# A change to a kernel

A Trainium2 kernel in raw Bass. Each change is traced through the code before it is run; then its result is given, and at the end why.

## The inputs

From the reference program:

~~~python
D_MODEL = 1024
BATCH = 1
SEQ = 512
DEPTH = 2
N_MIX_HEADS = 16
HEAD_DIM = D_MODEL // N_MIX_HEADS
N_HEADS_DIL = 6
DILATED_PAIRS = ((128, 1), (512, 4), (2048, 16))
N_HEADS_DIFF = 4
DIFF_QK_DIM = HEAD_DIM // 2
N_HEADS_SB = 6
D_MIX = (N_HEADS_DIL + N_HEADS_DIFF + N_HEADS_SB) * HEAD_DIM
IN_SIZES = (N_HEADS_DIL * HEAD_DIM,) * 3 + (N_HEADS_DIFF * 2 * DIFF_QK_DIM,) * 2 + (N_HEADS_DIFF * HEAD_DIM,) + (N_HEADS_SB * HEAD_DIM,) * 3
D_IN = sum(IN_SIZES)
D_FF = 2816
Q_BLOCK = 128
NORM_EPS = 1e-6
N_NORMS = 6
D_MIX_2 = D_MODEL
HG_WIDTH = D_MIX_2 // 2
HG_HEAD_DIM = 128
HG_HEADS = HG_WIDTH // HG_HEAD_DIM
HG_CHUNK = 64
NSA_WIDTH = D_MIX_2 - HG_WIDTH
NSA_HEAD_DIM = 64
NSA_HEADS = NSA_WIDTH // NSA_HEAD_DIM
NSA_KV_GROUPS = 2
NSA_HPG = NSA_HEADS // NSA_KV_GROUPS
CMP_BLOCK = 32
CMP_STRIDE = 16
CMP_HIDDEN = 128
SLC_BLOCK = 64
SLC_TOPK = 16
SLC_LOCAL = 2
WINDOW = 512
Q_BLOCK_2 = 64
N_BUCKETS = 32
MAX_DISTANCE = 128
ALPHA = (2.0 * DEPTH) ** 0.25
def setup_inputs(seed=0):
    out = dict(first_inputs(seed))
    for name, value in second_inputs(seed + 1).items():
        if name != "x":
            out[name + "_2"] = value
    return out
def setup_inputs(seed=0):
    import zlib
    import numpy as np
    out = dict(_drawn_inputs(seed))
    spreads = {}
    factors = {'diff_subln_gain': 3.321,
     'hg_lb_param_2': 4.544,
     'hg_norm_w_2': 8.0,
     'cmp_pos_k_2': 64.0,
     'cmp_pos_v_2': 47.011,
     'rel_bias_2': 8.0}
    for name, (base, spread) in spreads.items():
        noise = np.random.default_rng([zlib.crc32(name.encode()), seed]).standard_normal(out[name].shape)
        drawn = base * np.exp(spread * noise) if base else spread * noise
        out[name] = __import__('jax').numpy.asarray(drawn.astype(out[name].dtype))
    for name, factor in factors.items():
        out[name] = (out[name] * factor).astype(out[name].dtype)
    return out
~~~

## The kernel

This version passes the check below. Parts that the changes do not touch are left out, as marked.

~~~python
from contextlib import ExitStack
import math
import numpy as np
import concourse.bass as bass
from concourse import mybir
F32 = mybir.dt.float32
F32R = mybir.dt.float32r
BF16 = mybir.dt.bfloat16
ALU = mybir.AluOpType
ACT = mybir.ActivationFunctionType
AX_X = mybir.AxisListType.X
P = 128
S = 512
NT = S // P
D = 1024
KD = D // P
FF = 2816
KF = FF // P
DEPTH = 2
NSLOT = 2
WIDE = KD * P
# ... lines 22 to 24 left out
EPS_RMS = 1e-6
# ... lines 26 to 29 left out
DH = 64
QA, KA, QB, KB, QC, KC = 0, 3, 6, 8, 10, 13
HG = 4
NSA = 8
LEVELS = 7
CMP_END = 31
NCMP = 31
VG = 280
VG_ROWS = (2, 2, 2, 2)
class Layout:
    def __init__(self, tensor, width):
        self.tensor, self.width, self.at = tensor, width, 0
# ... lines 42 to 48 left out
def build(nc, t):
    ctx = ExitStack()
    with ctx:
        bank = [ctx.enter_context(nc.psum_tensor(f"bank{i}", [P, 512], F32)) for i in range(8)]
        base = -(-nc.sbuf_base // 64) * 64
        def at(name, floats, shape, dt=F32):
# ... lines 55 to 59 left out
        hH = at("hH", 8192, [P, KD, S], F32R)
        hL = at("hL", 12288, [P, KD, S], F32R)
# ... lines 62 to 66 left out
        mats = at("mats", 26112, [P, 7, P])
        matsb = at("matsb", 27008, [P, 2, P], BF16)
        M = 27136
        guH = at("guH", M, [P, KF, S], F32R)
# ... lines 71 to 74 left out
        MW = ((nc.sbuf_usable_end - base) // 4 - M - S) // 16 * 16
# ... lines 76 to 79 left out
        mix = at("mix", M, [P, MW])
        projT = mix[:, 0:16 * S].rearrange("p (c s) -> p c s", c=16)
        nsem = {}
        def sem(name):
            nsem[name] = ctx.enter_context(nc.semaphore(name))
            return nsem[name]
# ... lines 86 to 88 left out
        slots_done = sem("slots_done")
# ... lines 90 to 94 left out
        h_hi = sem("h_hi")
        gsteps = sem("gsteps")
# ... lines 97 to 102 stand in the diff
        ln_ready = sem("ln_ready")
        rs_ready = sem("rs_ready")
# ... lines 105 to 107 left out
        par_in = sem("par_in")
# ... lines 109 to 114 left out
        tp_free = sem("tp_free")
# ... lines 116 to 125 left out
        o_taken = sem("o_taken")
# ... lines 127 to 143 left out
        c_hid = sem("c_hid")
        c_act = sem("c_act")
        c_out = sem("c_out")
        c_done = sem("c_done")
# ... lines 148 to 155 left out
        k_back = sem("k_back")
        suf_ready = sem("suf_ready")
        suf_exp = sem("suf_exp")
# ... lines 159 to 167 left out
        st_ready = sem("st_ready")
        ho_ready = sem("ho_ready")
        hsq = sem("hsq")
        hsum = sem("hsum")
        hrs = sem("hrs")
        hout = sem("hout")
        hmix = sem("hmix")
        silu_g = sem("silu_g")
        gate_ready = sem("gate_ready")
        sc = Layout(work, 3072)
        sq = sc.take(2 * S).rearrange("p (b s) -> p b s", b=2)
        lnv = sc.take(S)
        rs = sc.take(S)
        tmp = sc.take(2 * S).rearrange("p (b s) -> p b s", b=2)
# ... lines 182 to 184 left out
        NEG1, MEAN, HEAD_MEAN, NEG_FROM, IDENT, AFTER, MASK = range(7)
        onesD, blk64, negL, ident, negones = (mats[:, i, :] for i in (MEAN, HEAD_MEAN, NEG_FROM, IDENT, NEG1))
        def slot_sem(eng, n, i=0, per=0):
            eng.wait_ge(slot_in[n % NSLOT], i * (16 * per // NSLOT) + 16 * (n // NSLOT + 1))
        def landed(eng, n, i=0, per=0):
            eng.wait_ge(w_lo, i * per + (n + 1))
# ... lines 191 to 195 left out
        def product(eng, out, n, c0, c1, hi, lo, first, last, per=0):
            a, b = (v[:, c0:c1] for v in parts_of(n, per))
            eng.matmul(out, a, hi, start=first, stop=False)
            eng.matmul(out, a, lo, start=False, stop=False)
            return eng.matmul(out, b, hi, start=False, stop=last)
        def load(eng, n, src, width, i=0, per=0):
# ... lines 202 to 204 left out
        def stream(eng, layer, arr, first, count, n0, width):
            def src(k):
                return arr[bass.ds(layer, 1), bass.ds(k, 1), :, 0:width].rearrange("a b p n -> (a b p) n")
            loops = count // NSLOT
            if loops:
                with eng.Fori(0, loops) as i:
                    for k in range(NSLOT):
                        load(eng, n0 + k, src(i * NSLOT + (first + k)), width, i, NSLOT)
            for k in range(loops * NSLOT, count):
                load(eng, n0 + k, src(first + k), width)
# ... lines 215 to 220 left out
        def hi(eng, n, width=WIDE, i=0, per=0):
            if n >= total_slots[0]:
                return
            slot_sem(eng, n, i, per)
            if per or (n >= NSLOT and n not in spares):
                eng.wait_ge(slots_done, i * per + (n - NSLOT + 1))
            eng.activation(parts_of(n, per)[0][:, 0:width], ring[:, n % NSLOT, 0:width], ACT.Copy).then_inc(w_hi, 1)
        def lo(eng, n, width=WIDE, i=0, per=0):
            if n >= total_slots[0]:
                return
            eng.wait_ge(w_hi, i * per + (n + 1))
            h, l = parts_of(n, per)
            eng.tensor_tensor(l[:, 0:width], ring[:, n % NSLOT, 0:width], h[:, 0:width],
                              ALU.subtract).then_inc(w_lo, 1)
        total_slots = [3]
        widths = []
        def width(n):
            return widths[n] if n < len(widths) else WIDE
        def los(eng, a, b):
            for n in range(a, b):
                lo(eng, n, width(n))
        def add_squares(eng, r, m, i=0, per=0):
# ... lines 243 to 261 left out
        def pe_stat_in(eng, p, columns=False):
# ... lines 263 to 268 left out
        def act_root(eng, q, eps, on=6):
# ... lines 270 to 306 left out
        def dve_post(eng, q, n, g, h0=None, gains=None, b=None):
# ... lines 308 to 316 left out
        def pair_of(eng, n, h0, banks=(0, 2)):
# ... lines 318 to 325 left out
        def pe_ffn(eng, c, n0, h0, free, stat=None):
# ... lines 327 to 375 left out
        def act_y(eng, r, n1, per_tile, m, i=0, per=0):
# ... lines 377 to 379 left out
        def dve_y(eng, r, m, i=0, per=0):
# ... lines 381 to 389 left out
        def act_silu(eng, c, n0, stat=None):
# ... lines 391 to 470 left out
        T_BANKS = (0, 2)
        V_BANKS = ((3, 4, 5, 6), (7, 4, 5, 6))
        def pe_proj_T(eng, n0, a, z, banks, h0=None, stat=None):
            j = a
            if h0 is not None:
                pair_of(eng, n0, h0, banks[0:2])
                j = a + 2
            for j in range(j, z):
                if j >= len(banks):
                    eng.wait_ge(tp_free, j - len(banks) + 1)
                n = n0 + j - a
                landed(eng, n)
                for kc in range(KD):
                    mm = product(eng, bank[banks[j % len(banks)]][:, :], n, kc * P, (kc + 1) * P,
                                 hH[:, kc, :], hL[:, kc, :], kc == 0, kc == KD - 1)
                mm.then_inc(slots_done, 1)
                if stat is not None and j == 2:
                    pe_stat_in(eng, stat, columns=True)
        def dve_proj_T(eng, n0, scales):
            for j, f in enumerate(scales):
# ... lines 491 to 506 stand in the diff
        def pe_proj_N(eng, n0, banks, w=512, per=(2, 2, 2, 2), taken=None):
            kc = 0
            for s, count in enumerate(per):
                n = n0 + s
                landed(eng, n)
                for k in range(count):
                    a, b = (v[:, k * w:(k + 1) * w] for v in parts_of(n))
                    for tile in range(NT):
                        out = bank[banks[tile]][:, 0:w]
                        if taken and kc == 0:
                            eng.wait_ge(vp_free, taken[tile])
                        x, y = (v[:, kc, tile * P:(tile + 1) * P] for v in (hH, hL))
                        eng.matmul(out, x, a, start=(kc == 0), stop=False)
                        eng.matmul(out, x, b, start=False, stop=False)
                        mm = eng.matmul(out, y, a, start=False, stop=(kc == KD - 1))
                    kc += 1
                mm.then_inc(slots_done, 1)
        def dve_proj_N(eng, n0, banks, dst, w=512, slots=4, scale=None):
            eng.wait_ge(slots_done, n0 + slots)
            for b in range(NT):
                if scale is None:
                    eng.tensor_copy(dst[:, b, :], bank[banks[b]][:, 0:w]).then_inc(vp_free, 1)
                else:
                    eng.tensor_scalar(dst[:, b, :], bank[banks[b]][:, 0:w], scale[:, b:b + 1], None,
                                      ALU.mult).then_inc(vp_free, 1)
        V1 = yT[:, :, :].rearrange("p c s -> p (c s)").rearrange("p (b n) -> p b n", b=NT)
        sc = Layout(mix, MW)
        sc.take(16 * S)
        tab1 = sc.take(10 * S).rearrange("p (h s) -> p h s", h=10)
        PR = 12
# ... lines 537 to 554 left out
        for u, (pair, i) in enumerate(units):
            first_map.append(len(maps))
            maps += [(u, g, w) for w in range(1 if pair < DIL // 2 else 2) for g in range(2)]
        TURNED, HEADS_OUT = (4, 5), 7
# ... lines 559 to 600 left out
            def mean_square(n):
                eng.wait_ge(d_sq, n + 1)
                eng.matmul(bank[6][:, :], blk64, dsq, start=True, stop=True).then_inc(d_sum, 1)
# ... lines 604 to 786 left out
        def act_stick(eng):
            def first(h):
# ... lines 789 to 800 left out
                eng.activation(softp[:, h % 2, :], absz, ACT.Ln, bias=1.0).then_inc(z_ln, 1)
            def weights(h):
# ... lines 803 to 805 left out
                for a in range(NT):
                    c0, c1 = zcols(a, a * P, S)
                    t0 = triangle(a)
                    eng.activation(wts[:, h % 2, t0:t0 + c1 - c0], zb(h, a)[:, c0:c1], ACT.Exp).then_inc(z_w, 1)
            def take(pair):
                eng.wait_ge(z_pv, 2 * pair + 2)
                eng.activation(hH[:, 5 + pair, :], bank[7][:, :], ACT.Copy).then_inc(o_hi, 1)
            first(0)
            for h in range(SB):
                if h + 1 < SB:
                    first(h + 1)
                weights(h)
# ... lines 818 to 824 stand in the diff
                for kc in range(KD):
# ... lines 826 to 832 stand in the diff
        found = {"slot_in0": 32, "slot_in1": 32, "w_hi": 3, "w_lo": 3, "slots_done": 2, "h_hi": KD, "h_ready": KD,
# ... lines 834 to 855 left out
        turned, biases = (mix[:, a:a + NSA * S].rearrange("p (h s) -> p h s", h=NSA) for a in (1536, 16384))
# ... lines 857 to 928 left out
        with nc.Fori(0, DEPTH) as layer:
            with nc.Block() as block:
                @block.sync
                def _(sp):
                    sp.dma_start(small[:, 0:48], of_layer(layer, "gains1")).then_inc(par_in, 16)
                    sp.dma_start(small[:, 98:100], of_layer(layer, "subg")).then_inc(par_in, 16)
                    sp.dma_start(lam_in[:, 0:129], of_layer(layer, "lam")).then_inc(par_in, 16)
                    sp.dma_start(gnext, of_layer(layer, "gnext")).then_inc(par_in, 16)
# ... lines 937 to 939 left out
                    sp.wait_ge(slots_done, n_in)
# ... lines 941 to 947 left out
                def _(pe):
# ... lines 949 to 952 left out
                    pe_proj_N(pe, n_in + 16, V_BANKS[0])
                    pe_proj_N(pe, n_in + 20, V_BANKS[1], taken=(1, 2, 3, 4))
# ... lines 955 to 961 stand in the diff
                    pair_of(pe, n_next, 24)
                @block.scalar
                def _(act):
                    act_ffn(act, 0, 0, n_ffn0, 0)
                    act.wait_ge(par_in, 64)
# ... lines 967 to 969 left out
                    act.activation(rlog, bank[7][:, 0:NT], ACT.Ln, bias=EPS_RMS).then_inc(r_steps, 1)
                    act.wait_ge(r_steps, 1)
                    act.activation(rcol, rlog, ACT.Exp, scale=-0.5).then_inc(r_steps, 1)
                    act_hi(act, n_in + 4, 22)
                    act.wait_ge(seq, 4)
                    act.activation(lamtmp[:, 2:4], lamtmp[:, 0:2], ACT.Exp).then_inc(par_ready, 1)
# ... lines 976 to 1034 left out
        HQ, HGT, NQ, KCM, VCM, KSL, KWI = 0, 4, 8, 12, 13, 14, 15
        yflat = yT[:, :, :].rearrange("p c s -> p (c s)")
        sc = Layout(mix, MW)
        sc.take(16 * S)
        forget_at = sc.at
# ... lines 1040 to 1045 stand in the diff
        posk, posv, w2k, w2v = par[:, 0:32], par[:, 32:64], par[:, 64:128], par[:, 128:192]
        gwcol = par[:, 192:193]
# ... lines 1048 to 1056 left out
        winK = sc.take(32 * NCMP).rearrange("p (i n) -> p i n", i=16)
        winV = sc.take(32 * NCMP).rearrange("p (i n) -> p i n", i=16)
        w1k = yflat[:, 0:2048].rearrange("p (i n) -> p i n", i=16)
        w1v = yflat[:, 2048:4096].rearrange("p (i n) -> p i n", i=16)
        sc.at = both_at
        kN = sc.take(2048).rearrange("p (b n) -> p b n", b=NT)
        kT = sc.take(2048).rearrange("p (h s) -> p h s", h=HG)
# ... lines 1064 to 1068 left out
        ST = sc.take(512).rearrange("p (r s) -> p r s", r=4)
# ... lines 1070 to 1074 left out
        QI = yflat[:, 3584:4096].rearrange("p (r s) -> p r s", r=4)
        KDE = yflat[:, 2048:3584].rearrange("p (b n) -> p b n", b=3)
        def wide(v):
            return v.unsqueeze(1).broadcast_to([P, NT, 512])
# ... lines 1079 to 1086 stand in the diff
            step(eng.tensor_scalar(logB, T1[:, 1, :], flags[:, 1:2], None, ALU.mult), f_dve)
            step(eng.tensor_tensor(T1[:, 2, :], T1[:, 0, :], T1[:, 1, :], ALU.subtract), f_dve)
# ... lines 1089 to 1103 stand in the diff
        def act_forget(eng, n):
            if n in (1, 2, 4, 5, 9):
                eng.wait_ge(f_act, n)
            if n == 0:
                eng.wait_ge(f_dve, 1)
                step(eng.activation(T1[:, 1, :], T1[:, 0, :], ACT.Abs), f_act)
            elif n == 1:
                step(eng.activation(T1[:, 1, :], T1[:, 1, :], ACT.Exp, scale=-1.0), f_act)
            elif n == 2:
                step(eng.activation(T1[:, 1, :], T1[:, 1, :], ACT.Ln, bias=1.0), f_act)
            elif n == 3:
                eng.wait_ge(f_dve, 5)
                eng.wait_ge(vp_free, 4)
                step(eng.activation(T1, LF, ACT.Abs), f_act)
            elif n == 4:
                step(eng.activation(T1, T1, ACT.Exp, scale=-1.0), f_act)
            elif n == 5:
                step(eng.activation(T1, T1, ACT.Ln, bias=1.0), f_act)
            elif n == 6:
                eng.wait_ge(f_dve, 9)
                step(eng.activation(T1, T1, ACT.Abs), f_act)
            elif n == 7:
                step(eng.activation(kN, kN, ACT.Exp), f_act)
            elif n == 8:
                eng.wait_ge(f_act, 7)
# ... lines 1129 to 1137 stand in the diff
                    for odd in range(2):
                        out = dst[odd * DH:(odd + 1) * DH, :, g * NCMP:(g + 1) * NCMP]
                        for half in range(2):
                            at_pos = pos_[lo:lo + DH, 16 * half + odd:16 * half + odd + 15:2]
                            eng.tensor_tensor(out[:, 8 * half:8 * half + 8, :],
                                              src[:, odd:odd + 15:2, half:half + NCMP],
                                              at_pos.unsqueeze(2).broadcast_to([DH, 8, NCMP]),
                                              ALU.add).then_inc(win, 1)
# ... lines 1146 to 1157 stand in the diff
                           start=True, stop=True, skip_group_check=True)
            for r in range(4):
                g = r % 2
                mm = eng.matmul(bank[7][32 * r:32 * r + NCMP, 0:DH], chid[:, 1, g * NCMP:(g + 1) * NCMP], w2v,
                                start=True, stop=True, skip_group_check=True)
            mm.then_inc(c_out, 1)
        def act_compress(eng):
            eng.wait_ge(c_hid, 1)
# ... lines 1166 to 1168 left out
        def dve_compress(eng):
            eng.wait_ge(c_out, 1)
            eng.tensor_copy(kcmp[:, 0:NCMP], bank[6][:, 0:NCMP]).then_inc(c_done, 1)
# ... lines 1172 to 1196 stand in the diff
                eng.tensor_tensor(KDE[:, b, :], KDE[:, b, :], kN[:, b, :], ALU.mult).then_inc(kd_ready, 1)
        HU = HG * NT
        def pe_hgrn(eng):
            eng.wait_ge(suf_exp, 3)
            eng.wait_ge(kd_ready, 3)
            eng.wait_ge(vp_free, 8)
            def decays(u):
# ... lines 1204 to 1206 left out
                for half in range(2):
                    mm = eng.matmul(bank[half][:, :], LF[:, b, h * P:(h + 1) * P],
                                    span[:, half * 512:half * 512 + 512], start=True, stop=True)
                mm.then_inc(dec_ready, 1)
            def scores(u):
# ... lines 1212 to 1217 left out
                    eng.matmul(bank[2 + l // 4][:, (l % 4) * P:(l % 4 + 1) * P], KL[:, u % 2, l, :],
                               QR[:, u % 2, l, :], start=True, stop=True, skip_group_check=True)
# ... lines 1220 to 1229 stand in the diff
                eng.matmul(bank[7][:, 0:P], KDE[:, b, h * P:(h + 1) * P], HV[:, b, h * P:(h + 1) * P],
                           start=True, stop=True).then_inc(u_ready, 1)
            def output(u):
                h, b = divmod(u, NT)
                eng.wait_ge(a_sum, u + 1)
                if b == 0 and h >= 2:
                    eng.wait_ge(hout, h - 1)
                o = bank[4 + h % 2][:, b * P:(b + 1) * P]
                mm = eng.matmul(o, HV[:, b, h * P:(h + 1) * P], scs[:, u % 2, :], start=True,
                                stop=(b == 0), skip_group_check=True)
                if b:
                    n = 3 * h + b - 1
                    eng.wait_ge(st_ready, n + 1)
                    mm = eng.matmul(o, ST[:, n % 4, :], QI[:, u % 4, :], start=False, stop=True,
                                    skip_group_check=True)
                mm.then_inc(ho_ready, 1)
            decays(0)
            for u in range(HU + 2):
                if u < HU:
# ... lines 1249 to 1261 stand in the diff
                    eng.wait_ge(dec_ready, u + 1)
                    if u >= 2:
                        eng.wait_ge(q_dec, 2 * u - 2)
                        eng.wait_ge(k_dec, u - 1)
                        eng.wait_ge(st_ready, (u - 1) // NT * 3 + min((u - 1) % NT, 3))
                    for half in range(2):
                        eng.activation(E[:, u % 2, half * 512:half * 512 + 512], bank[half][:, :],
                                       ACT.Exp).then_inc(dec_exp, 1)
                if u >= 2 and (u - 2) % NT == NT - 1 and u - 2 < HU:
# ... lines 1271 to 1280 stand in the diff
                    eng.activation(rs, lnv, ACT.Exp, scale=-0.5).then_inc(hrs, 1)
        def dve_hgrn(eng):
            eng.wait_ge(k_back, 4)
            def queries(u):
# ... lines 1285 to 1290 left out
                    eng.wait_ge(ho_ready, u - 3)
# ... lines 1292 to 1299 stand in the diff
                        queries(u + 1)
# ... lines 1301 to 1303 left out
                    for half in range(2):
                        eng.tensor_tensor(AM[:, half * 512:half * 512 + 512], bank[2 + half][:, :],
                                          lmask[:, half * 512:half * 512 + 512], ALU.mult).then_inc(a_mask, 1)
                    if b < NT - 1:
# ... lines 1308 to 1311 left out
                        if b == 0:
                            eng.tensor_copy(ST[:, n % 4, :], bank[7][:, 0:P]).then_inc(st_ready, 1)
                        else:
                            eng.wait_ge(st_ready, n)
                            eng.scalar_tensor_tensor(ST[:, n % 4, :], ST[:, (n - 1) % 4, :],
                                                     E[:, u % 2, 1023:1024], bank[7][:, 0:P],
                                                     ALU.mult, ALU.add).then_inc(st_ready, 1)
                    eng.wait_ge(a_mask, 2 * u + 2)
                    if u >= 2:
# ... lines 1321 to 1333 stand in the diff
                eng.wait_ge(dec_exp, 2 * u + 2)
                if u >= 2:
                    eng.wait_ge(a_ready, u - 1)
                eng.tensor_tensor(KL[:, u % 2, :, :], E[:, u % 2, 0:LEVELS * P].rearrange("p (l s) -> p l s", l=LEVELS),
                                  kT[:, h, b * P:(b + 1) * P].unsqueeze(1).broadcast_to([P, LEVELS, P]),
                                  ALU.mult).then_inc(k_dec, 1)
            def gated(h, part):
                full = projT[:, HGT + h, :]
                if part == 0:
                    eng.wait_ge(hout, h + 1)
                    eng.wait_ge(silu_g, 4)
# ... lines 1345 to 1365 stand in the diff
        st3 = sc.take(64)
# ... lines 1367 to 1369 left out
        CMP, SLC, WIN = range(3)
        MADE = ((CMP, 0), (SLC, 1), (CMP, 1), (SLC, 0), (WIN, 1), (WIN, 0))
        READ = ((SLC, 1), (CMP, 0), (CMP, 1), (SLC, 0), (WIN, 1), (WIN, 0))
# ... lines 1373 to 1376 left out
        def cmp_slot(u, g):
            hp, i = divmod(u, NT)
            at = 64 * (i % 2) + 32 * g
            return pslot_c[:, hp % 2, i // 2, at:at + cw(i)]
        def score_bank(w, g, m):
            if w == CMP:
                return bank[4][:, 64 * g:64 * g + m]
# ... lines 1384 to 1390 stand in the diff
                for o, (w, g) in enumerate(MADE):
                    lo = g * DH
                    keys = (kcmp[lo:lo + DH, 0:cw(i)], projT[lo:lo + DH, KSL, 0:n], projT[lo:lo + DH, KWI, 0:n])[w]
# ... lines 1394 to 1399 left out
            def turn(u, w):
                i = u % NT
                for g in range(2):
# ... lines 1403 to 1405 left out
                    for j in range(i + 1):
                        mm = eng.transpose(bank[5 + g][:, j * P:(j + 1) * P], pslot[u % 3][:, w - 1, g, j * P:(j + 1) * P],
                                           ident)
                    mm.then_inc(p_turn, 1)
# ... lines 1410 to 1542 left out
        def dve_sum(eng, q, n1, per_tile, m, i=0, per=0):
# ... lines 1544 to 1549 left out
        def add_output(eng, q, m, i=0, per=0):
# ... lines 1551 to 1557 left out
        def pe_layer_norm(eng, q):
            eng.wait_ge(acc_steps, 8 * q + 8)
            eng.matmul(bank[6][:, :], onesD, acc, start=True, stop=True).then_inc(stat_ready, 1)
# ... lines 1561 to 1564 left out
        def dve_ln(eng, q, g, b, h0):
            eng.wait_ge(stat_ready, q + 1)
            for m in range(KD):
                eng.tensor_tensor(yT[:, m, :], yT[:, m, :], bank[6][:, :], ALU.subtract).then_inc(c_ready, 1)
            dve_post(eng, q, 8 * q, g, h0, b=b)
        def act_ln(eng, q):
            for m in range(KD):
                eng.wait_ge(c_ready, 8 * q + m + 1)
# ... lines 1573 to 1580 stand in the diff
        spares.clear()
        spares.update((2, n_ffn2 + 2, n_next2 + 2))
        widths += [WIDE] * n_vg + [c * VG for c in VG_ROWS]
        with nc.Fori(0, DEPTH) as layer:
# ... lines 1585 to 1603 stand in the diff
                    stream(sp, layer, t["w8_2"], 26, KD - 2 + A, n_out2 + 2, WIDE)
                    stream_down(sp, layer, t["down_2"], 0, n_ffn2 + A)
                    stream(sp, layer, t["next_2"], 0, 4, n_next2, WIDE)
# ... lines 1607 to 1629 stand in the diff
                    pair_of(pe, n_next2, 16)
# ... lines 1631 to 1652 stand in the diff
                        hi(act, n_out2 + m + 2)
# ... lines 1654 to 1658 left out
                    act_split(act, 8, None, False)
# ... lines 1660 to 1674 stand in the diff
                        dve_sum(dve, 0, n_out2, 1, m)
# ... lines 1676 to 1685 left out
                    add_output(dve, 1, KD - 1)
# ... lines 1687 to 1693 stand in the diff
                    lo(pool, n_next2 + 2)
# ... lines 1695 to 1703 left out
def constants():
# ... lines 1705 to 1708 left out
    mult = np.where((dist >= 0) & (count > 0), count, 1)
# ... lines 1710 to 1713 left out
    mats = np.zeros((7, P, P), np.float32)
    mats[0] = -1.0
    mats[1] = 1.0 / D
    mats[2] = (j // DH == k // DH) / DH
    mats[3] = -1.0 * (j >= k)
    mats[4] = np.eye(P)
    mats[5] = j > k
    mats[6] = np.where(j >= k, -BIG, 0.0)
    return table1, np.ascontiguousarray(mats.transpose(1, 0, 2))
def columns(w):
    k, n = w.shape
    return w.reshape(k // P, P, n // P, P).transpose(2, 1, 0, 3).reshape(n // P, P, k)
def rows(w, width, per):
    k, n = w.shape
    return w.reshape(k // P // per, per, P, width).transpose(0, 2, 1, 3).reshape(-1, P, per * width)
# ... lines 1729 to 1745 left out
    w8, w11 = [], []
# ... lines 1747 to 1794 left out
def laid_out_2(a, w_in_2, hg_lb_param_2, hg_norm_w_2, cmp_pos_k_2, cmp_w1_k_2, cmp_w2_k_2, cmp_pos_v_2,
# ... lines 1796 to 1802 left out
    w8, w11, vg, w1, par = [], [], [], {"k": [], "v": []}, []
    ln = []
    order = [h * DH + g * 4 * DH + d for h in range(4) for g in range(2) for d in range(DH)]
# ... lines 1806 to 1814 stand in the diff
        for kind, w in (("k", cmp_w1_k_2), ("v", cmp_w1_v_2)):
            w1[kind].append(w[l].reshape(16, 2, DH, P).transpose(1, 2, 0, 3).reshape(P, -1))
        pos = [np.concatenate([p[l].T] * 2, 0) for p in (cmp_pos_k_2, cmp_pos_v_2)]
        par.append(np.concatenate(pos + [cmp_w2_k_2[l], cmp_w2_v_2[l], hg_norm_w_2[l][:, None]], 1))
        ln.append(np.concatenate([by_partition(v[l]) for v in (ln1_g_2, ln1_b_2, ln2_g_2, ln2_b_2)], 1))
# ... lines 1820 to 1826 left out
def kernel(**inputs):
# ... lines 1828 to 1834 left out
    t["bias"] = nc.dram_tensor("bias", (P, NSA, S), F32).ap()
# ... lines 1836 to 1840 left out
~~~

## The check

Each version is built for the chip and then run in the instruction-level simulator with its race detector on. The run must end, and the outputs must be finite and agree with the reference within bounds. A version can fail by a data race, a semaphore race, a deadlock, NaN or inf, wrong values, a read of memory that it has not written, or a refusal by the build. The simulator fills memory that was never written with NaN and refuses most reads of bytes that still belong to an earlier tile.

## Change 1, to the kernel above

~~~diff
--- before.py
+++ after.py
@@ -97,6 +97,7 @@
         o_hi = sem("o_hi")
         tab_in = sem("tab_in")
         g_free = sem("g_free")
+        span_in = sem("span_in")
         silu_ready = sem("silu_ready")
         sq_ready = sem("sq_ready")
         sq_used = sem("sq_used")
@@ -491,16 +492,6 @@
                 eng.wait_ge(slots_done, n0 + j + 1)
                 eng.scalar_tensor_tensor(projT[:, j, :], bank[j % 3][:, :], f, rs,
                                          ALU.mult, ALU.mult).then_inc(tp_free, 1)
-        def act_proj_T(eng, n0, a, z, place, scale, forget):
-            for j in range(a, z):
-                n = n0 + j - a
-                eng.wait_ge(slots_done, n + 1)
-                p = place(j)
-                eng.activation(projT[:, p, :], bank[T_BANKS[j % 2]][:, :], ACT.Copy, scale=scale(p)).then_inc(tp_free, 1)
-                if n:
-                    hi(eng, n + 2, width(n + 2))
-                if forget:
-                    act_forget(eng, j - a)
         def act_hi(eng, n0, slots):
             for n in range(n0, n0 + slots):
                 hi(eng, n, width(n))
@@ -818,7 +809,7 @@
                 if h >= 2 and h % 2 == 0:
                     take(h // 2 - 1)
             take(2)
-        def pe_out(eng, n0, free, made):
+        def pe_out(eng, n0, free, made, parts_h, parts_l):
             def col(m):
                 free(eng, m)
                 landed(eng, n0 + m)
@@ -826,7 +817,7 @@
                     if m == 0 and made[kc]:
                         eng.wait_ge(*made[kc])
                     mm = product(eng, bank[4 + m % 2][:, :], n0 + m, kc * P, (kc + 1) * P,
-                                 hH[:, kc, :], hL[:, kc, :], kc == 0, kc == KD - 1)
+                                 parts_h[kc], parts_l[kc], kc == 0, kc == KD - 1)
                 mm.then_inc(slots_done, 1)
             for m in range(KD):
                 col(m)
@@ -955,7 +946,8 @@
                     pe_soft(pe)
                     pe_stick(pe)
                     pe_out(pe, n_out, rms_free(1), [(o_taken, 3), None, None, (d_out, 2), (d_out, 4)]
-                           + [(o_taken, 6 + pair) for pair in range(3)])
+                           + [(o_taken, 6 + pair) for pair in range(3)],
+                           [hH[:, kc, :] for kc in range(KD)], [hL[:, kc, :] for kc in range(KD)])
                     pe_stat_out(pe, 1)
                     pe_ffn(pe, 1, n_ffn1, 16, rms_free(2), stat=2)
                     pe_stat_out(pe, 2)
@@ -1040,6 +1032,7 @@
         LF = sc.take(2048).rearrange("p (b n) -> p b n", b=NT)
         HV = sc.take(2048).rearrange("p (b n) -> p b n", b=NT)
         tab2 = mix[:, forget_at:forget_at + NSA * S].rearrange("p (h s) -> p h s", h=NSA)
+        span_at = sc.at
         span = sc.take(1024)
         lmask = sc.take(1024)
         par = sc.take(64 + 128 + 1)
@@ -1079,8 +1072,9 @@
         def step(ins, count):
             ins.then_inc(count, 1)
         def dve_forget(eng):
-            eng.wait_ge(par_in, 96)
+            eng.wait_ge(slots_done, n_in2 + 3)
             step(eng.tensor_tensor(T1[:, 0, :], lbp1, lbp0, ALU.subtract), f_dve)
+            dve_windows(eng, 1)
             eng.wait_ge(f_act, 3)
             step(eng.scalar_tensor_tensor(T1[:, 1, :], T1[:, 0, :], 0.0, T1[:, 1, :], ALU.max, ALU.add), f_dve)
             eng.wait_ge(f_dve, 2)
@@ -1089,15 +1083,18 @@
             eng.wait_ge(f_dve, 4)
             step(eng.tensor_scalar(logA, T1[:, 2, :], flags[:, 0:1], flags[:, 2:3], ALU.mult, ALU.add), f_dve)
             eng.wait_ge(f_dve, 5)
+        def dve_forget_gates(eng):
             eng.wait_ge(f_act, 6)
             step(eng.scalar_tensor_tensor(T2, LF, 0.0, T1, ALU.min, ALU.subtract), f_dve)
             eng.wait_ge(f_dve, 6)
             step(eng.tensor_tensor(T2, T2, wide(logB), ALU.add), f_dve)
             eng.wait_ge(f_dve, 7)
+            eng.wait_ge(c_hid, 1)
             step(eng.tensor_tensor(kN, T2, LF, ALU.subtract), f_dve)
             step(eng.tensor_tensor(T1, wide(logA), T2, ALU.subtract), f_dve)
             eng.wait_ge(f_dve, 9)
             step(eng.tensor_tensor(LF, wide(logA), T2, ALU.max), f_dve)
+        def dve_forget_last(eng):
             eng.wait_ge(f_act, 10)
             eng.wait_ge(f_dve, 10)
             step(eng.tensor_tensor(LF, LF, T1, ALU.add), f_dve)
@@ -1129,9 +1126,10 @@
                 step(eng.activation(T1, T1, ACT.Exp, scale=-1.0), f_act)
             elif n == 9:
                 step(eng.activation(T1, T1, ACT.Ln, bias=1.0), f_act)
-        def dve_windows(eng):
-            eng.wait_ge(tp_free, 2)
-            for dst, j, pos_ in ((winK, KCM, posk), (winV, VCM, posv)):
+        def dve_windows(eng, kind):
+            if kind == 0:
+                eng.wait_ge(tp_free, 2)
+            for dst, j, pos_ in ((winK, KCM, posk), (winV, VCM, posv))[kind:kind + 1]:
                 for g in range(2):
                     lo = g * DH
                     src = projT[lo:lo + DH, j, :].rearrange("p (n i) -> p i n", i=16)
@@ -1146,12 +1144,13 @@
         def pe_compress(eng):
             eng.wait_ge(w_in1, 32)
             eng.wait_ge(win, 16)
-            eng.wait_ge(tp_free, 4)
+            eng.wait_ge(tp_free, 3)
             for kind, (w1, src) in enumerate(((w1k, winK), (w1v, winV))):
                 for i in range(16):
                     mm = eng.matmul(bank[0][:, kind * 64:kind * 64 + 2 * NCMP], w1[:, i, :], src[:, i, :],
                                     start=(i == 0), stop=(i == 15), skip_group_check=True)
             mm.then_inc(c_hid, 1)
+        def pe_compress_out(eng):
             eng.wait_ge(c_act, 1)
             for g in range(2):
                 eng.matmul(bank[6][g * DH:(g + 1) * DH, 0:NCMP], w2k, chid[:, 0, g * NCMP:(g + 1) * NCMP],
@@ -1172,25 +1171,52 @@
             for r in range(4):
                 rows_g = slice(32 * r, 32 * r + NCMP)
                 eng.tensor_copy(vcmp[rows_g, 0:DH], bank[7][rows_g, 0:DH]).then_inc(c_done, 1)
-        def pe_hgrn_keys(eng):
+        T2_ORDER = (KCM, VCM, HQ, HQ + 1, HQ + 2, HQ + 3, HGT, HGT + 1, HGT + 2, HGT + 3,
+                    KSL, KWI, NQ, NQ + 1, NQ + 2, NQ + 3)
+        T2_SLOT = (0, 1, 2, 7, 8, 9, 10, 11, 12, 13, 22, 23, 24, 25, 26, 27)
+        T2_EARLY = 10
+        K_BANKS, SUF_BANKS = (1, 3, 4, 5), (6, 7, 0)
+        def turn_bank(j):
+            return 6 if j >= T2_EARLY else T_BANKS[j % 2]
+        def act_turn(eng, j):
+            eng.wait_ge(slots_done, n_in2 + T2_SLOT[j] + 1)
+            p = T2_ORDER[j]
+            eng.activation(projT[:, p, :], bank[turn_bank(j)][:, :], ACT.Copy,
+                           scale=-DH ** -0.5 if NQ <= p < NQ + 4 else 1.0).then_inc(tp_free, 1)
+        def pe_turn(eng, j, kcs=range(KD)):
+            n = n_in2 + T2_SLOT[j]
+            if 0 in kcs:
+                eng.wait_ge(tp_free, j if j >= T2_EARLY else j - 1)
+                landed(eng, n)
+            for kc in kcs:
+                mm = product(eng, bank[turn_bank(j)][:, :], n, kc * P, (kc + 1) * P,
+                             hH[:, kc, :], hL[:, kc, :], kc == 0, kc == KD - 1)
+            if KD - 1 in kcs:
+                mm.then_inc(slots_done, 1)
+        def pe_hgrn_turn(eng):
             eng.wait_ge(f_act, 8)
             for h in range(HG):
                 for b in range(NT):
-                    mm = eng.transpose(bank[2 + h][:, b * P:(b + 1) * P], kN[:, b, h * P:(h + 1) * P], ident)
+                    mm = eng.transpose(bank[K_BANKS[h]][:, b * P:(b + 1) * P], kN[:, b, h * P:(h + 1) * P], ident)
                 mm.then_inc(k_turn, 1)
+        def pe_hgrn_suffix(eng):
             eng.wait_ge(f_dve, 11)
+            eng.wait_ge(c_done, 5)
+            eng.wait_ge(tp_free, 9)
+            eng.wait_ge(span_in, 16)
             for b in range(3):
-                eng.matmul(bank[[6, 7, 0][b]][:, :], mats[:, AFTER, :], LF[:, b, :],
+                eng.matmul(bank[SUF_BANKS[b]][:, :], mats[:, AFTER, :], LF[:, b, :],
                            start=True, stop=True).then_inc(suf_ready, 1)
-        def act_hgrn_keys(eng):
+        def act_hgrn_turn(eng):
             for h in range(HG):
                 eng.wait_ge(k_turn, h + 1)
                 if h == 0:
                     eng.wait_ge(f_dve, 10)
-                eng.activation(kT[:, h, :], bank[2 + h][:, :], ACT.Copy).then_inc(k_back, 1)
+                eng.activation(kT[:, h, :], bank[K_BANKS[h]][:, :], ACT.Copy).then_inc(k_back, 1)
+        def act_hgrn_suffix(eng):
             for b in range(3):
                 eng.wait_ge(suf_ready, b + 1)
-                eng.activation(KDE[:, b, :], bank[[6, 7, 0][b]][:, :], ACT.Exp).then_inc(suf_exp, 1)
+                eng.activation(KDE[:, b, :], bank[SUF_BANKS[b]][:, :], ACT.Exp).then_inc(suf_exp, 1)
         def dve_hgrn_keys(eng):
             for b in range(3):
                 eng.wait_ge(suf_exp, b + 1)
@@ -1220,10 +1246,18 @@
                 eng.matmul(bank[3][:, 3 * P:4 * P], kT[:, h, b * P:(b + 1) * P],
                            projT[:, HQ + h, b * P:(b + 1) * P], start=True, stop=True,
                            skip_group_check=True).then_inc(a_ready, 1)
+            def mean_square(h):
+                eng.wait_ge(hsq, h + 1)
+                eng.wait_ge(st_ready, min(3 * h + 6, 12))
+                if h == HG - 1:
+                    eng.wait_ge(hrs, 2 * h - 1)
+                eng.matmul(bank[7][:, :], onesD, sq[:, h % 2, :], start=True, stop=True).then_inc(hsum, 1)
             def update(u):
                 h, b = divmod(u, NT)
                 if b == NT - 1:
                     return
+                if b == 0 and h >= 2:
+                    eng.wait_ge(hrs, 2 * h - 3)
                 n = 3 * h + b
                 if n:
                     eng.wait_ge(st_ready, n)
@@ -1249,13 +1283,17 @@
                     if u + 1 < HU:
                         decays(u + 1)
                     scores(u)
+                    if u >= 7 and u % NT == NT - 1:
+                        mean_square(u // NT - 1)
                     update(u)
                 if 1 <= u <= HU:
                     output(u - 1)
-                if u >= 2 and (u - 2) % NT == NT - 1:
-                    h = (u - 2) // NT
-                    eng.wait_ge(hsq, h + 1)
-                    eng.matmul(bank[6][:, :], onesD, sq[:, h % 2, :], start=True, stop=True).then_inc(hsum, 1)
+                if u < 2 * LATE2:
+                    pe_turn(eng, T2_EARLY + u // 2, range(4 * (u % 2), 4 * (u % 2) + 4))
+            mean_square(HG - 1)
+        LATE2 = 16 - T2_EARLY
+        def late2_done(u):
+            return u // 2 - 1 if u % 2 == 0 and 1 <= u // 2 <= LATE2 else None
         def act_hgrn(eng):
             for u in range(HU + 4):
                 if u < HU:
@@ -1271,10 +1309,14 @@
                     h = (u - 2) // NT
                     eng.wait_ge(ho_ready, 4 * (h + 1))
                     eng.activation(sq[:, h % 2, :], bank[4 + h % 2][:, :], ACT.Square).then_inc(hsq, 1)
-                if u >= 4 and (u - 4) % NT == NT - 1:
-                    h = (u - 4) // NT
+                if late2_done(u) is not None:
+                    act_turn(eng, T2_EARLY + late2_done(u))
+                    n = n_in2 + T2_SLOT[T2_EARLY + late2_done(u)] + 2
+                    hi(eng, n, width(n))
+                if (u >= 8 and u % NT == 0) or u == HU + NT - 1:
+                    h = min(u // NT - 2, HG - 1) if u < HU + NT - 1 else HG - 1
                     eng.wait_ge(hsum, h + 1)
-                    eng.activation(lnv, bank[6][:, :], ACT.Ln, bias=EPS_RMS, scale=D / P).then_inc(hrs, 1)
+                    eng.activation(lnv, bank[7][:, :], ACT.Ln, bias=EPS_RMS, scale=D / P).then_inc(hrs, 1)
                     eng.wait_ge(hrs, 2 * h + 1)
                     if h:
                         eng.wait_ge(hout, h)
@@ -1292,8 +1334,16 @@
                 eng.tensor_tensor(QR[:, u % 2, :, :], E[:, u % 2, 0:LEVELS * P].rearrange("p (l s) -> p l s", l=LEVELS),
                                   q.unsqueeze(1).broadcast_to([P, LEVELS, P]), ALU.mult).then_inc(q_dec, 1)
                 eng.tensor_tensor(QI[:, u % 4, :], E[:, u % 2, LEVELS * P:8 * P], q, ALU.mult).then_inc(q_dec, 1)
+            def head_out(h):
+                eng.wait_ge(hrs, 2 * h + 2)
+                if h >= 2:
+                    eng.wait_ge(hmix, 3 * (h - 2) + 1)
+                eng.scalar_tensor_tensor(tmp[:, h % 2, :], bank[4 + h % 2][:, :], gwcol, rs,
+                                         ALU.mult, ALU.mult).then_inc(hout, 1)
             queries(0)
-            for u in range(HU + 3):
+            for u in range(HU + 1):
+                if u >= 8 and u % NT == 0:
+                    head_out(u // NT - 2)
                 if u < HU:
                     h, b = divmod(u, NT)
                     if u + 1 < HU:
@@ -1321,13 +1371,7 @@
                         eng.wait_ge(ho_ready, u - 1)
                     eng.tensor_reduce(scs[:, u % 2, :], AM.rearrange("p (l s) -> p s l", l=8), AX_X,
                                       ALU.add).then_inc(a_sum, 1)
-                if u >= 3 and (u - 3) % NT == NT - 1:
-                    h = (u - 3) // NT
-                    eng.wait_ge(hrs, 2 * h + 2)
-                    if h >= 2:
-                        eng.wait_ge(hmix, 3 * (h - 2) + 1)
-                    eng.scalar_tensor_tensor(tmp[:, h % 2, :], bank[4 + h % 2][:, :], gwcol, rs,
-                                             ALU.mult, ALU.mult).then_inc(hout, 1)
+            head_out(HG - 1)
         def pool_hgrn(eng):
             def keys(u):
                 h, b = divmod(u, NT)
@@ -1345,21 +1389,24 @@
                     eng.tensor_tensor(full, tmp[:, h % 2, :], full, ALU.mult).then_inc(hmix, 1)
                 elif part == 1:
                     eng.wait_ge(hmix, 3 * h + 1)
-                    eng.tensor_copy(hH[:, h, :], full).then_inc(hmix, 1)
+                    eng.tensor_copy(guH[:, HQ + h, :], full).then_inc(hmix, 1)
                 else:
                     eng.wait_ge(hmix, 3 * h + 2)
-                    eng.tensor_tensor(hL[:, h, :], full, hH[:, h, :], ALU.subtract).then_inc(hmix, 1)
+                    eng.tensor_tensor(guH[:, HGT + h, :], full, guH[:, HQ + h, :], ALU.subtract).then_inc(hmix, 1)
             eng.wait_ge(k_back, 4)
             for u in range(HU):
                 keys(u)
-                if u >= 7 and (u - 7) % NT < 3:
-                    gated((u - 7) // NT, (u - 7) % NT)
-            for u in range(HU, HU + 7):
-                if (u - 7) % NT < 3:
-                    gated((u - 7) // NT, (u - 7) % NT)
+                if late2_done(u) is not None:
+                    n = n_in2 + T2_SLOT[T2_EARLY + late2_done(u)] + 2
+                    lo(eng, n, width(n))
+                if u >= 9 and (u - 9) % NT < 3:
+                    gated((u - 9) // NT, (u - 9) % NT)
+            for u in range(HU, HU + 8):
+                if (u - 9) % NT < 3:
+                    gated((u - 9) // NT, (u - 9) % NT)
         sc.at = both_at
         pslot = [sc.take(4 * S).rearrange("p (w g s) -> p w g s", w=2, g=2) for _ in range(2)]
-        pslot.append(mix[:, 0:4 * S].rearrange("p (w g s) -> p w g s", w=2, g=2))
+        pslot.append(mix[:, span_at:span_at + 4 * S].rearrange("p (w g s) -> p w g s", w=2, g=2))
         probS = sc.take(4096)
         probC = projT[:, KCM:KCM + 2, :]
         pslot_c = sc.take(4 * P).rearrange("p (r m n) -> p r m n", r=2, m=2)
@@ -1384,7 +1431,7 @@
             return bank[2 * (w - 1) + g][:, 0:m]
         def pe_nsa(eng):
             eng.wait_ge(hout, 4)
-            eng.wait_ge(c_done, 5)
+            eng.wait_ge(tp_free, 16)
             def scores(u):
                 hp, i = divmod(u, NT)
                 n = (i + 1) * P
@@ -1573,8 +1620,8 @@
                 eng.wait_ge(sq_used, 8 * q + m + 1)
                 eng.activation(sq[:, m % 2, :], yT[:, m, :], ACT.Square).then_inc(sq_ready, 1)
             act_root(eng, q, EPS_LN, 7)
-        n_in2, n_vg = 0, 24
-        n_out2 = n_vg + len(VG_ROWS)
+        n_in2, n_vg = 0, 18
+        n_out2 = 28
         n_ffn2 = n_out2 + KD
         n_next2 = n_ffn2 + FFN_SLOTS
         total_slots[0] = n_next2 + 3
@@ -1585,19 +1632,21 @@
             with nc.Block() as block:
                 @block.sync
                 def _(sp):
+                    stream(sp, layer, t["w8_2"], 4, 1, n_in2 + 4, WIDE)
                     sp.dma_start(par, of_layer(layer, "par2")).then_inc(par_in, 16)
                     sp.dma_start(small[:, 0:32], of_layer(layer, "ln2")).then_inc(par_in, 16)
                     sp.dma_start(flags, of_layer(layer, "flags")).then_inc(par_in, 16)
                     sp.dma_start(T2[:, 2:4, :], of_layer(layer, "lbp")).then_inc(par_in, 16)
-                    sp.dma_start(mix[:, forget_at + 4096:forget_at + 6144], t["table2"]).then_inc(par_in, 16)
                     sp.dma_start(valid, t["valid"]).then_inc(par_in, 16)
                     sp.dma_start(w1k, of_layer(layer, "w1k")).then_inc(w_in1, 16)
-                    stream(sp, layer, t["w8_2"], 4, 1, n_in2 + 4, WIDE)
+                    stream(sp, layer, t["w8_2"], 5, 1, n_in2 + 5, WIDE)
                     sp.dma_start(w1v, of_layer(layer, "w1v")).then_inc(w_in1, 16)
-                    stream(sp, layer, t["w8_2"], 5, 19, n_in2 + 5, WIDE)
+                    stream(sp, layer, t["w8_2"], 6, 2, n_in2 + 6, WIDE)
+                    sp.dma_start(mix[:, span_at:span_at + 2048], t["table2"]).then_inc(span_in, 16)
+                    stream(sp, layer, t["w8_2"], 8, 10, n_in2 + 8, WIDE)
                     for k, c in enumerate(VG_ROWS):
                         load(sp, n_vg + k, t["vg_2"][bass.ds(layer, 1), k, :, 0:c * VG].rearrange("a p n -> (a p) n"), c * VG)
-                    stream(sp, layer, t["w8_2"], 24, 2, n_out2, WIDE)
+                    stream(sp, layer, t["w8_2"], 18, 8, n_in2 + 22, WIDE)
                     sp.wait_ge(ho_ready, HU)
                     sp.wait_ge(bias_out, 16)
                     sp.dma_start(tab2, t["bias"]).then_inc(tab_in, 16)
@@ -1607,23 +1656,29 @@
                     slot_sem(sp, n_next2 + 3)
                 @block.tensor
                 def _(pe):
-                    pe_proj_T(pe, n_in2 + 2, 2, 4, T_BANKS)
-                    pe_proj_N(pe, n_in2 + 4, (1, 3, 4, 5))
+                    pe_turn(pe, 2)
+                    pe_proj_N(pe, n_in2 + 3, (1, 3, 4, 5))
                     pe_compress(pe)
-                    pe_proj_T(pe, n_in2 + 8, 4, 16, T_BANKS)
+                    pe_turn(pe, 3)
+                    pe_compress_out(pe)
+                    for j in range(4, T2_EARLY - 1):
+                        pe_turn(pe, j)
                     pe.wait_ge(vp_free, 4)
-                    pe_proj_N(pe, n_in2 + 20, (1, 3, 4, 5))
-                    pe.wait_ge(tp_free, 16)
-                    pe.wait_ge(c_done, 5)
+                    pe_hgrn_turn(pe)
+                    pe_turn(pe, T2_EARLY - 1)
+                    pe_hgrn_suffix(pe)
+                    pe.wait_ge(k_back, HG)
+                    pe_proj_N(pe, n_in2 + 14, (1, 3, 4, 5))
+                    pe.wait_ge(tp_free, T2_EARLY)
+                    pe.wait_ge(suf_exp, 3)
                     pe_proj_N(pe, n_vg, (6, 7, 0, 2), VG, VG_ROWS)
                     pe.wait_ge(vp_free, 12)
-                    pe.wait_ge(c_done, 5)
-                    pe.wait_ge(par_in, 96)
-                    pe_hgrn_keys(pe)
                     pe_hgrn(pe)
                     pe_nsa(pe)
                     pe_out(pe, n_out2, ln_free(0), [(hmix, 12), None, None, None]
-                           + [(o_taken, 1 + pair) for pair in range(4)])
+                           + [(o_taken, 1 + pair) for pair in range(4)],
+                           [guH[:, HQ + h, :] for h in range(HG)] + [hH[:, kc, :] for kc in range(HG, KD)],
+                           [guH[:, HGT + h, :] for h in range(HG)] + [hL[:, kc, :] for kc in range(HG, KD)])
                     pe_layer_norm(pe, 0)
                     pe_ffn(pe, 0, n_ffn2, 8, ln_free(1))
                     pe_layer_norm(pe, 1)
@@ -1631,22 +1686,32 @@
                 @block.scalar
                 def _(act):
                     act.preload_act_table_set(EXP_LN)
-                    def place(j):
-                        return KCM + j if j < 4 else j - 4
-                    def scale(p):
-                        return -DH ** -0.5 if NQ <= p < NQ + 4 else 1.0
-                    act_proj_T(act, n_in2, 0, 4, place, scale, False)
-                    act_hi(act, n_in2 + 6, 4)
+                    for j in range(3):
+                        act_turn(act, j)
+                        if j:
+                            hi(act, n_in2 + j + 2)
+                    for n in range(3):
+                        act_forget(act, n)
+                    act_hi(act, n_in2 + 5, 4)
+                    for n in range(3, 6):
+                        act_forget(act, n)
                     act_compress(act)
                     act.preload_act_table_set(EXP_LN)
-                    act_proj_T(act, n_in2 + 8, 4, 16, place, scale, True)
+                    for j in range(3, T2_EARLY):
+                        act_turn(act, j)
+                        hi(act, n_in2 + T2_SLOT[j] + 2)
+                        if 5 <= j <= 8:
+                            act_forget(act, j + 1)
+                        if j == T2_EARLY - 2:
+                            act_hgrn_turn(act)
+                    act_hgrn_suffix(act)
+                    act.wait_ge(tp_free, T2_EARLY)
                     for h in range(HG):
                         act.activation(projT[:, HGT + h, :], projT[:, HGT + h, :], ACT.Silu).then_inc(silu_g, 1)
                     act.preload_act_table_set(EXP_LN)
-                    act_hi(act, n_in2 + 22, 4 + len(VG_ROWS))
+                    act_hi(act, n_in2 + 16, 8)
                     act.wait_ge(vp_free, 12)
                     act.activation(gate, vg[:, :, 256:280], ACT.Exp, scale=-1.0).then_inc(gate_ready, 1)
-                    act_hgrn_keys(act)
                     act_hgrn(act)
                     act_nsa(act)
                     for m in range(KD):
@@ -1660,15 +1725,18 @@
                     hi(act, n_next2 + 2)
                 @block.vector
                 def _(dve):
-                    dve.wait_ge(par_in, 96)
-                    dve_windows(dve)
-                    dve_proj_N(dve, n_in2 + 4, (1, 3, 4, 5), LF)
+                    dve.wait_ge(par_in, 80)
+                    dve_windows(dve, 0)
+                    dve_forget(dve)
+                    dve_proj_N(dve, n_in2 + 3, (1, 3, 4, 5), LF)
+                    dve_forget_gates(dve)
                     dve_compress(dve)
-                    dve_forget(dve)
-                    dve_proj_N(dve, n_in2 + 20, (1, 3, 4, 5), HV)
+                    dve_forget_last(dve)
+                    dve_hgrn_keys(dve)
+                    dve_proj_N(dve, n_in2 + 14, (1, 3, 4, 5), HV)
                     dve_proj_N(dve, n_vg, (6, 7, 0, 2), vg, VG, len(VG_ROWS))
                     dve_gates(dve)
-                    dve_hgrn_keys(dve)
+                    dve.wait_ge(span_in, 16)
                     dve_hgrn(dve)
                     dve_nsa(dve)
                     for m in range(KD):
@@ -1687,7 +1755,7 @@
                     dve_ln(dve, 1, g2, b2, 16)
                 @block.gpsimd
                 def _(pool):
-                    los(pool, 3, n_out2 + 2)
+                    los(pool, 3, n_in2 + 24)
                     pool_hgrn(pool)
                     los(pool, n_out2 + 2, n_ffn2 + 2)
                     pool_ffn(pool, n_ffn2)
@@ -1806,9 +1874,9 @@
     for l in range(DEPTH):
         c = np.cumsum([0, 512, 512, 512, 512, 512] + [128] * 6 + [24])
         hq, hf, hi, hg, nq, kc, vc, ks, vs, kw, vw, gt = (w_in_2[l][:, c[i]:c[i + 1]] for i in range(12))
-        turned = np.concatenate([hq, hg, nq[:, order]], 1)
-        w8 += [columns(np.concatenate([kc, vc, ks, kw], 1)), rows(hf, 512, 2), columns(turned),
-               rows(hi, 512, 2), columns(np.concatenate([w_out_2[l][:512], w_out_2[l][512:][order]])),
+        w8 += [columns(np.concatenate([kc, vc, hq[:, :P]], 1)), rows(hf, 512, 2),
+               columns(np.concatenate([hq[:, P:], hg], 1)), rows(hi, 512, 2),
+               columns(np.concatenate([ks, kw, nq[:, order]], 1)), columns(np.concatenate([w_out_2[l][:512], w_out_2[l][512:][order]])),
                gate_up(w_ffn_gate_2[l], w_ffn_up_2[l])]
         vg.append(parts(np.concatenate([vs, vw, gt], 1).reshape(KD, P, VG), VG_ROWS, VG))
         w11.append(down(w_ffn_down_2[l]))
~~~

### Trace

1. The diff in order.
 - New semaphore `span_in`. `act_proj_T` goes.
 - `pe_out` takes operand lists; the first block passes the old `hH`/`hL`.
 - `span_at` names the table's place. `dve_forget` splits in three and starts on `slots_done`; `dve_windows` takes a kind; `pe_compress` splits.
 - `T2_ORDER`, `T2_SLOT`, `act_turn`, `pe_turn` appear; key turning uses banks 1,3,4,5 and suffixes 6,7,0.
 - Mean squares move from bank 6 to bank 7; six projections run inside `pe_hgrn` on bank 6.
 - `head_out` moves; gated outputs go to `guH`; `pslot[2]` moves to `span_at`.
 - Slot numbers, DMA order, engine programs and host weight order change.

2. Does each slot carry the right weights? Host columns: `kc,vc,hq0` is 3 slots, `hf` rows 4, `hq1..3,hg` 7, `hi` 4, making indices 0-17; then `ks,kw,nq` 6 (18-23) and the output matrix from 24. `T2_SLOT` gives 0-2, 7-13, 22-27, with N projections at 3-6 and 14-17 and vg at 18-21. `stream(... 18, 8, n_in2 + 22)` fills 22-29, and the later stream starts at index 26, slot 30. All agree. PE issues slots 2, 3-6, 7-13, 14-17, 18-21, 22-27, so `slots_done` keeps its meaning.

3. Does every slot get one `hi` and one `lo`, in order? ACT: 3,4; 5-8; then `T2_SLOT[j] + 2` for j=3..9 gives 9-15; `act_hi(act, n_in2 + 16, 8)` gives 16-23; the late ones give 24-29; the output loop begins at 30. Pool: `los(pool, 3, n_in2 + 24)`, 24-29 in `pool_hgrn`, then 30. `hi(14)` at j=8 needs `slots_done` 13, which is slot 12, turn 8: already waited for. `hi(23)` needs 22, the last vg slot, which needs no later ACT work. This closes.

4. Parameters: five DMAs raise `par_in` to 80, and DVE waits for 80. PE's wait for 96 is gone. PE reads `w2k` only after `c_act`, which follows `c_hid`, `win` 16 and so DVE's wait. PE reads `span` after `span_in` 16 in `pe_hgrn_suffix`; DVE waits for it before `lmask`. Two 1024-float takes match the 2048-float DMA.

5. Early phase. `dve_windows(dve, 0)` waits `tp_free` 2, and kinds 0 and 1 are KCM and VCM, j=0 and 1, so kind 1 is covered too. Eight increments each give `win` 16. ACT's forget steps 0-2 need `f_dve` 1, issued after `slots_done` 3, which needs only `tp_free` 1. Forget 3 needs `f_dve` 5 and `vp_free` 4; DVE gets there through `f_act` 3 and `slots_done` 7. No cycle.

6. Is anything overwritten now that forget precedes compression? `sc.at = both_at` precedes `kN`. If `kN` lies on the windows, its write sits behind `eng.wait_ge(c_hid, 1)`, after the last window read. The lines that place `T1` and `T2` are left out, so `T1` against windows or spare weights cannot be settled; the added `slots_done` wait orders it after slot 2's read.

7. Banks early. Bank 0: turn 2 drains at `tp_free` 3, then compression; turn 4 follows PE's `c_act` wait. Suffix on bank 0 waits `tp_free` 9, which is turn 8; banks 6 and 7 wait `c_done` 5. Key turning in 1,3,4,5 follows `vp_free` 4; `HV` reuses them after `k_back` 4. The vg product in 6,7,0,2 follows `suf_exp` 3 and `tp_free` 10. ACT at j=8 waits for `k_turn`, and PE issues `pe_hgrn_turn` before turn 9, so that does not lock. `kT` waits `f_dve` 10 only; formerly `vp_free` 12 implied 11 as well. `T1` is still read by step 11, but the explicit 10 matches the last read of `T2`; where `T1` lies is unprinted.

8. Late projections. PE u=0,1 do turn 10; ACT u=2 takes it after exp(2), raising `tp_free` to 11; PE u=2 waits for 11. ACT u=2 needs PE u=1 only. Slot 24 gets `hi` at ACT u=2 and `lo` at Pool u=2, and PE reads it at u=4. Last: turn 15 in PE u=10,11, taken at ACT u=12. Bank 6's group starts at kc 0 and continues at kc 4 with nothing else in that bank, so its has_written bits survive, by the rule the Trainium skill gives under "PSUM — Partial Sum Buffer".

9. Could bank 7 collide, now shared by updates and mean squares? `mean_square(0)` at PE u=7 waits `st_ready` 6, covering updates n=0..5. `update(8)` waits `hrs` 1, the Ln read. `mean_square(1)` at u=11 waits 9; `update(12)` waits `hrs` 3; `mean_square(2)` at 15 waits 12; the final one waits `hrs` 5. Every change of owner carries a wait.

10. Does the hgrn chain lock? Squares run at ACT u=5,9,13,17; Ln at 8,12,16,19. ACT u=8 needs `hsum` 1 from PE u=7, which needs `hsq` 1 from ACT u=5. DVE u=8 runs `head_out(0)` on `hrs` 2. `output(8)` at PE u=9 waits `hout` 1. At u=12, DVE needs `hrs` 4; ACT 12 needs PE 11, which needs DVE 10. At the end, `head_out(3)` waits `hmix` 4, from Pool u=13. Pool's last part is u=23, inside `HU + 8`; `hmix` reaches 12.

11. `guH[:, HQ + h, :]` shares bytes with `projT[:, HQ + h, :]`. The write waits `hout` h+1, behind head h's outputs and hence its scores and queries. `guH[:, HGT + h, :]` is written in place over `full`, elementwise, behind `hmix` 3h+2. `pe_out` waits `hmix` 12. Leaving `hH` intact is needed, since turn 15 still reads it at PE u=10. `pslot[2]` on span follows `hout` 4, after the `lmask` and `span` reads; the bias DMA covers 4096 floats from `forget_at` and stops before it. `pe_nsa` waits `tp_free` 16 for bank 6 and the queries.

12. Weighed: no printed wait is unreachable, no bank lacks an owner wait and the weight order matches. The riskiest new access is the bank 7 mean square among state updates, closed by `eng.wait_ge(hrs, 2 * h - 3)` and `st_ready`. The residual doubt is the unprinted placement of `T1`/`T2` and other scratch. The forecast is a pass.

Verdict before the run: it passes the check (chance of passing: 77 in 100).

### Result

The version passed the check. It also gave the right result on a Trainium2 chip.

## Why change 1 passed

A near version failed with a data race:

~~~text
RaceCondition: Single-core race (core 0)
READ(mix_69) without proper synchronization with prior op WRITE(mix_69) which is Activation instruction #990, but this READ is only synchronized with Activation instructions through #985.
Prior Instruction I-8401 : ACT Activation wait:S[slots_done]>=14 out=[dt.float32@mix_69_set+3584:[[25552, 128], [1, 512]]] in=[dt.float32@bank2_set:[[512, 128], [1, 512]], 0, 1, 0] func=ActivationFunctionType.Copy  update:S[tp_free]++1
Current Instruction I-8414 : ACT Activation out=[dt.float32@mix_69_set+3584:[[25552, 128], [1, 512]]] in=[dt.float32@mix_69_set+3584:[[25552, 128], [1, 512]], 0, 1, 0] func=ActivationFunctionType.Silu  update:S[silu_g]++1
~~~

From that version to this one:

~~~diff
--- before.py
+++ after.py
@@ -1706,4 +1706,5 @@
                             act_hgrn_turn(act)
                     act_hgrn_suffix(act)
+                    act.wait_ge(tp_free, T2_EARLY)
                     for h in range(HG):
                         act.activation(projT[:, HGT + h, :], projT[:, HGT + h, :], ACT.Silu).then_inc(silu_g, 1)
~~~

The change moves the last `HGT` turn next to the gate activation. `T2_ORDER[9]` is `HGT + 3`, so turn 9 writes `projT[:, 7, :]`, offset 7 × 512 = 3584, and raises `tp_free` to 10. The `Silu` for h = 3 then reads those bytes on the same engine. `act.wait_ge(tp_free, T2_EARLY)` waits for 10, so the write has completed.

Nothing else printed reaches that far. `act_hgrn_suffix` waits for PE's suffix products, which wait `tp_free` 9 (turn 8) and `f_dve` 11, hence `f_act` 10. The near version lacks only the added wait. Its message names the pair: the write after `slots_done` >= 14 from bank 2 at offset 3584, read by `Silu`, ordered only through #985. That #985 is forget step 9 is likely: the four `kT` copies would be 986 to 989, and turn 9 is #990.

In the kernel before, `HGT + 3` was turn 11 (`tp_free` 12). Turn 15 on PE waited for 14, and ACT's wait on turn 15's `slots_done` carried that back.

The rule comes from the message: ScalarE issue order does not order a read after a write. The Trainium skill measures such stale reads on VectorE, and for a ScalarE accumulator. The near version on a chip: not run.

The trace in hindsight. The forecast was right. Steps 7 to 9 carry it: the early bank owners, the six late projections on bank 6 and the shared bank 7 recount correctly. No step, however, tested ACT reading back its own turn 9 in the `Silu` loop; step 7 cites `tp_free` 10 only as PE's wait for the vg product, so the place where the near version broke went unexamined. Step 6, and the `T1` remark in step 7, rested on left-out placement lines; the pass settles those doubts for the simulator, and the chip gave the right result.

To carry over. When a reordering makes an engine's last write in a series the input of its own next loop, check that a wait covers that very write's count, since waits inherited from a longer series (here turn 15 covering turn 11) may now stop one short.
